# A change to a kernel

A Trainium2 kernel in raw Bass. Each change is traced through the code before it is run; then its result is given, and at the end why.

## The inputs

From the reference program:

~~~python
D_MODEL = 1024
BATCH = 1
SEQ = 1024
DEPTH = 1
GLA_HEADS = 4
GLA_DK = 64
GLA_DV = 128
GLA_QK_WIDTH = GLA_HEADS * GLA_DK
GLA_WIDTH = GLA_HEADS * GLA_DV
GATE_RANK = 16
GATE_NORMALIZER = 16.0
CHUNK = 64
CONV_WIDTH = D_MODEL // 2
CONV_GROUPS = 8
CONV_K = 3
MIX_WIDTH = GLA_WIDTH + CONV_WIDTH
D_FF = int(math.ceil(8 * D_MODEL / 3 / 256) * 256)
NORM_EPS = 1e-6
COL_Q = GLA_QK_WIDTH
COL_K = GLA_QK_WIDTH
COL_V = GLA_WIDTH
COL_G = GLA_WIDTH
COL_A = GATE_RANK
COL_CB = CONV_WIDTH
COL_CC = CONV_WIDTH
COL_CH = CONV_WIDTH
IN_COLS = COL_Q + COL_K + COL_V + COL_G + COL_A + COL_CB + COL_CC + COL_CH
CHUNK_2 = 128
A_WIDTH = D_MODEL
A_GROUPS = 8
A_GROUP_DIM = A_WIDTH // A_GROUPS
N_HEADS = 16
HEAD_DIM = 64
B_WIDTH = N_HEADS * HEAD_DIM
DILATED_PATTERNS = ((128, 1), (512, 4), (2048, 16))
BLOCK = 128
N_BRANCHES = 2
EPS = 1e-6
NEG_INF = -1e30
IN_COLS_2 = 3 * A_WIDTH + 4 * B_WIDTH + N_BRANCHES * D_MODEL
_drawn_inputs = setup_inputs
def setup_inputs(seed=0):
    out = dict(first_inputs(seed))
    for name, value in second_inputs(seed + 1).items():
        if name != "x":
            out[name + "_2"] = value
    return out
def setup_inputs(seed=0):
    import zlib
    import numpy as np
    out = dict(_drawn_inputs(seed))
    spreads = {}
    factors = {'b_gate': 8.0,
     'gla_norm_g': 6.447,
     'norm2_g': 4.673,
     'norm_f_g': 2.711,
     'b_s_2': 8.289,
     'g_v_2': 24.472}
    for name, (base, spread) in spreads.items():
        noise = np.random.default_rng([zlib.crc32(name.encode()), seed]).standard_normal(out[name].shape)
        drawn = base * np.exp(spread * noise) if base else spread * noise
        out[name] = __import__('jax').numpy.asarray(drawn.astype(out[name].dtype))
    for name, factor in factors.items():
        out[name] = (out[name] * factor).astype(out[name].dtype)
    return out
~~~

## The kernel

This version passes the check below. Parts that the changes do not touch are left out, as marked.

~~~python
import concourse.bass as bass
from concourse import mybir
from contextlib import ExitStack
import numpy as np
P = 128
D = 1024
S = 1024
KT = D // P
HALF = 512
EPS = 1e-6
GLA_HEADS, DK, DV, CHUNK, RANK = 4, 64, 128, 64, 16
NCH = S // CHUNK
NBLK = S // P
D_FF = 2816
HEADS, DH = 16, 64
PAIRS = HEADS // 2
# ... lines 17 to 19 left out
U_CONV = 13
# ... lines 21 to 31 left out
U_PA, U_PB, U_WO = 173, 181, 189
# ... lines 33 to 73 left out
class Unit:
    def __init__(self, c, reg=None, a=0):
        self.c, self.reg, self.a = c, reg, a
    def plus(self, n):
        return Unit(self.c + n, self.reg, self.a)
# ... lines 79 to 81 left out
    def count(self, n=0):
        return self.c + n if self.reg is None else self.reg * self.a + (self.c + n)
# ... lines 84 to 86 left out
class Pair:
    def __init__(self, off, reg=None):
        self.off, self.reg = off, reg
    def count(self, per, k):
        k += per * self.off
        return k if self.reg is None else self.reg * per + k
    def unit(self, m):
        c = U_ATT + 4 * self.off + m
        return Unit(c) if self.reg is None else Unit(c, self.reg, 4)
    def index(self, per=1, k=0):
        return self.count(per, k)
    def before(self):
        return Pair(self.off - 1, self.reg)
def after(pair, m):
    return (pair, 1) if m == 1 else (Pair(pair.off + 1, pair.reg), 0)
def steps_before(m):
    return 12 * (m // 2) + 4 * (m % 2)
def turns_before(m):
    return 4 * m
NORMED_FOR_TURN = (2, 4, 6, 6)
LATE_TURNS = ((0, 0), (3, 1), (0, 1), (1, 0)), ((1, 1), (2, 0), (2, 1), (3, 0))
LATE_BLOCKS = ((0, 0, 1, 3, 0), (0, 1, 1, 7, 3), (1, 0, 2, 4, 0)), ((0, 0, 2, 5, 1), (1, 0, 2, 6, 2))
# ... lines 109 to 125 stand in the diff
DVE_REST = "X1 u0 X2 u1 j0 j1 X3 j2 j3 j4 O l0 j5 X4 l1 X5 l2 X6 l3 X7"
def late_position(n):
    return (n + 4) % 8
V_TURNED = {"v0": 0, "v1": 0, "c0": 1, "c1": 1}
V_SPLIT = {"v0": 1, "v1": 1, "c0": 1, "c1": 2}
def steps(text, before=True, done=True, head=True, m=0, v_at=V_SPLIT):
    for x in text.split():
        kind, n = x[0], int(x[1:] or 0)
        if not ((kind in "topwlamduxj" and not before) or (kind in "Oy" and not done)
# ... lines 135 to 150 left out
def two_blocks(nc, xT, weights, vecs, gate_up, mix_w, mix_b, dist, logm, ident, out):
# ... lines 152 to 155 left out
    with ctx:
        at = {}
        top = (nc.sbuf_base + 63) // 64 * 64
        def place(name, cols, dt=f32, offset=None, rows=P):
            nonlocal top
            shape = [rows] + (list(cols) if isinstance(cols, (list, tuple)) else [cols])
            size = 4 * int(np.prod(shape[1:]))
            if offset is None:
                offset, top = top, top + (size + 63) // 64 * 64
            at[name] = offset
            return nc.alloc_sbuf_tensor_at(name, shape, dt, offset=offset)
        XH = place("x_hi", [KT, S], f32r)
        XL = place("x_lo", [KT, S], f32r)
        WK = place("work", [20, S])
        XR = place("residual", [KT, S])
        wk, xr = at["work"], at["residual"]
# ... lines 172 to 175 left out
        IDN = place("identity", P)
        ONES = place("ones", P)
        R = place("rstd", S)
        RT = place("rstd_tokens", [4, NBLK])
# ... lines 180 to 200 left out
        MIXED = [XR[:, 6], XR[:, 7], WK[:, U_V], WK[:, U_V + 1], WK[:, 13], WK[:, 14], WK[:, 15], WK[:, 19]]
        Q2 = place("att_q", S, f32, xr)
        K2 = place("att_k", S, f32, xr + 4096)
        VT = place("att_v", S, f32, xr + 8192)
        QS = place("att_q_split", S, f32r, xr + 12288)
        KH = place("att_k_hi", S, f32r, xr + 16384)
        KL = place("att_k_lo", S, f32r, xr + 20480)
        VHL = place("att_v_split", [2, NBLK, P], f32r, xr + 24576)
        VCL = place("att_v_classes", [2, NBLK, P], f32r, wk + 6 * 4096)
        DIST = place("distances", S, f32, wk)
        LOGM = place("log_counts", S, f32, wk + 4096)
        PB0 = place("att_p_early", [4, HALF], f32, wk + 2 * 4096)
        PB1 = place("att_p_late", [8, 2 * P], f32, wk + 4 * 4096)
        PHL = place("att_p_split", [2, 2, HALF], f32r, wk + 8 * 4096)
        Y = place("att_y", S, f32, wk + 10 * 4096)
        MXL = place("att_mixed", S, f32, wk + 11 * 4096)
# ... lines 217 to 224 stand in the diff
        GAB = place("att_gates", [2, S], f32, wk + 18 * 4096)
        XV, XHV, XLV = (t[:].rearrange("p (j e) s -> p e j s", e=2) for t in (XR, XH, XL))
        TX = place("x_sums_split", [3, 2, 4, HALF], f32r, wk)
        WRB = place("w_raw_b", [2, KT, P], f32, wk + 12 * 4096)
        WS = place("w_sums", [4, 4, P], f32, wk + 14 * 4096)
        GATE = WK[:, 16]
        UB = place("p1_p6", HALF, f32, wk + 19 * 4096)
        XSUM = place("x_sum", [4, HALF], f32, wk + 18 * 4096)
# ... lines 233 to 238 left out
        WKR = place("work_split", [20, S], f32r, wk)
        RAW_UP = place("gate_up_w", 2 * P, f32, wk + 14 * 4096, rows=6 * RANK)
        A_SPLIT = place("a_split", S, f32r, wk + 13 * 4096, rows=6 * RANK)
# ... lines 242 to 246 left out
        def by_class(t):
            return t.rearrange("p (a r) -> p r a", r=4)
        def in_turn(t):
# ... lines 250 to 255 stand in the diff
            return ctx.enter_context(nc.psum_tensor(name, shape, f32))
        PD = psum("dense", [P, 2, S])
        PA = psum("aux", [P, 4, HALF])
# ... lines 259 to 262 left out
        d_ya, d_yb = dram("kept_ya", KT), dram("kept_yb", KT)
# ... lines 264 to 274 left out
        w_hi, w_lo, mm_done, evac = sem("w_hi"), sem("w_lo"), sem("mm_done"), sem("evac")
# ... lines 276 to 296 left out
        q_hi, k_hi, q_lo, k_lo, bias = sem("q_hi"), sem("k_hi"), sem("q_lo"), sem("k_lo"), sem("bias")
        vt_step, v_hi, v_lo = sem("vt_step"), sem("v_hi"), sem("v_lo")
        s_ready, ttr, ex, rl, pn = sem("s_ready"), sem("ttr"), sem("ex"), sem("rl"), sem("pn")
        late_step, stat_moved = sem("late_step"), sem("stat_moved")
        tab_moved, tab_step = sem("tab_moved"), sem("tab_step")
        t_ready, ph, pl, pv, o_half, yh = (sem(n) for n in ("t_ready", "ph", "pl", "pv", "o_half", "yh"))
        g_act, ya_up, yb_up = sem("gate_act"), sem("ya_up"), sem("yb_up")
# ... lines 304 to 309 left out
        sp_ya = sem("sp_ya")
# ... lines 311 to 381 left out
        def _(sp):
            def load(u):
                if u.c >= 2:
                    sp.wait_ge(w_lo, u.count(-1))
                sp.dma_start(WR[:, u.slot].rearrange("p k c -> p (k c)"),
                             weights[where(u.c) if u.reg is None else u.count()]).then_inc(w_raw[u.slot], 16)
# ... lines 388 to 401 left out
            sp.dma_start(IDN[:], ident).then_inc(tab_in, 16)
# ... lines 403 to 532 left out
            sp.dma_start(MXL[:], d_mix[0]).then_inc(mx_in, 16)
# ... lines 534 to 552 left out
            sp.wait_ge(q_lo, 2 * HEADS)
            sp.wait_ge(k_lo, 2 * HEADS)
            sp.wait_ge(vt_step, 5 * PAIRS)
            for k in range(KT):
                if k == 3:
                    sp.wait_ge(s_ready, 24 * PAIRS)
# ... lines 559 to 561 left out
                sp.wait_ge(sp_ya, 16 * k + 16)
                sp.dma_start(XR[:, k % 6], d_ya[k]).then_inc(a_in[k % 6], 16)
# ... lines 564 to 596 left out
        def _(pool):
            def split(u):
# ... lines 599 to 602 left out
                last.then_inc(w_lo, 1)
# ... lines 604 to 611 left out
            for n, ks in enumerate(FIRST_W):
                pool.wait_ge(w_first, n + 1)
                pool.tensor_tensor(WL[:, 0, ks], WR[:, 0, ks], WH[:, 0, ks].bitcast(f32), ALU.subtract
                                   ).then_inc(*((w_lo, 1) if n else (w_lo_first, 1)))
            for t in (DIST_CLASS, LOGM_CLASS):
                pool.memset(t[:, 640:S], 0.0).then_inc(tab_step, 1)
            def cut_tables():
                for n, (table, classes) in enumerate(((DIST_ALL, DIST_CLASS), (LOGM_ALL, LOGM_CLASS))):
                    pool.tensor_copy(table[:, 6 * P:S], by_class(classes)[:, 0]).then_inc(tab_step, 1)
# ... lines 621 to 624 left out
                pool.tensor_tensor(LOGM_ALL[:, HALF:S], LOGM_ALL[:, HALF:S], FAR[:, HALF:S], ALU.add).then_inc(tab_step, 1)
# ... lines 626 to 646 left out
            def lo_half(p, i):
# ... lines 648 to 650 left out
                pool.tensor_tensor(WL[:, h // 2, at4], quarter(p, i), WH[:, h // 2, at4].bitcast(f32),
                                   ALU.subtract).then_inc(*((d_lo, 1) if i < 6 else (w_lo, 2)))
# ... lines 653 to 661 left out
            for q in range(V_DUOS):
                for i in range(7):
                    lo_half(DUOS + q, i)
                    if i == 2 and group(q) is not None:
                        mask(group(q))
            splits(U_ATT, 2)
# ... lines 668 to 685 stand in the diff
                pool.wait_ge(rs, 6 + t)
                for k in ENDED_BY_ACT[t]:
                    dst = XR[:, k, LAST[t]]
                    pool.tensor_tensor(dst, dst, R[:, LAST[t]], ALU.mult).then_inc(fin_pool, 1)
        @block.tensor
        def _(pe):
            def unit(u, H=XH, L=XL, nk=KT, ready=None, between=None, half=None, banks=None, freed=None):
                pe.wait_ge(w_hi, u.count(1))
                pe.wait_ge(w_lo, u.count(1))
                if u.c >= 2 and not banks:
                    pe.wait_ge(evac, u.count(-1))
                order = [(t, k) for t in range(2) for k in range(nk)]
                if ready:
                    order = [(t, k) for k in range(nk) for t in range(2)]
                if ready and banks:
                    order[:4] = (0, 0), (0, 1), (1, 0), (1, 1)
                for g, (t, k) in enumerate(order):
                    dst = PD[:, u.slot, t * HALF:(t + 1) * HALF]
                    if ready and t == 0:
                        pe.wait_ge(ready[0], ready[1] + k + 1)
                    if banks and k == 0:
                        for there in banks[t]:
                            pe.wait_ge(*there)
                    tok = slice(t * HALF, (t + 1) * HALF)
                    hi, lo = (H[k][:, tok], L[k][:, tok]) if isinstance(H, list) else (H[:, k, tok], L[:, k, tok])
                    pe.matmul(dst, WH[:, u.slot, k], hi, start=(k == 0), stop=False)
                    pe.matmul(dst, WH[:, u.slot, k], lo, start=False, stop=False)
                    last = pe.matmul(dst, WL[:, u.slot, k], hi, start=False, stop=(k == nk - 1))
                    if freed is not None and t == 1 and k < 3:
                        last.then_inc(freed, 1)
                    if t == 1 and k == nk - 1:
                        last.then_inc(mm_done, 1)
                    elif half is not None and k == nk - 1:
                        last.then_inc(half, 1)
                    if between:
                        between(g)
# ... lines 722 to 747 left out
            def q_part(k):
# ... lines 749 to 751 left out
                if k == 2:
                    pe.wait_ge(w_first, 2)
                    pe.wait_ge(w_lo, 1)
# ... lines 755 to 763 left out
            def rank_part(k):
                if k == 0:
                    pe.wait_ge(w_lo, 2)
# ... lines 767 to 812 left out
            def scores(j):
# ... lines 814 to 819 left out
                for b in range(NBLK):
                    tok = slice(b * P, (b + 1) * P)
                    for p in range(2):
                        rows = slice(p * DK, (p + 1) * DK)
# ... lines 824 to 865 left out
            def times(p, i, hi, lo, b, first):
                pe.wait_ge(*product(p, i, d_hi, w_hi))
                pe.wait_ge(*product(p, i, d_lo, w_lo))
# ... lines 869 to 955 left out
            for q in range(V_DUOS):
# ... lines 957 to 959 left out
                elif g is not None:
                    parts = dict(beside2=lambda: gating_transposes(g), beside5=lambda: mixing(g))
                pair_of_units(DUOS + q, **parts)
            def v_transposes(pair, q):
# ... lines 964 to 984 stand in the diff
                if sb and n == 0:
# ... lines 986 to 1000 stand in the diff
                dst = PA[:, bank, 0:2 * P if sb else (n + 1) * P]
                pe.matmul(dst, q, hi, start=True, stop=False)
# ... lines 1003 to 1019 stand in the diff
                    for b in range(4):
                        last = pe.transpose(PA[:, bank, b * P:(b + 1) * P],
                                            PB1[:, 2 * k + b // 2, b % 2 * P:(b % 2 + 1) * P], IDN[:])
                elif sb:
                    for at, (b, now) in enumerate(LATE_TURNS[k - 2]):
                        last = pe.transpose(PA[:, bank, at * P:(at + 1) * P], PB1[:, 4 + b, now * P:(now + 1) * P], IDN[:])
                else:
                    for b in range(k, 4):
                        last = pe.transpose(PA[:, bank, b * P:(b + 1) * P], PB0[:, b, k * P:(k + 1) * P], IDN[:])
                last.then_inc(t_ready, 1)
            def weigh_v(pair, m, k):
                base, sb, h = turns_before(m), m % 2, m // 2
# ... lines 1032 to 1053 stand in the diff
                def between(g):
                    for kind, n in steps(PE_STEPS[m % 2][g], before=bool(before), m=m, v_at=V_TURNED):
                        if kind == "s":
# ... lines 1057 to 1071 left out
            def rest(g):
# ... lines 1073 to 1098 left out
            def piece_of_last(m, t, between=None):
                u = Unit(U_WO + m)
                if t == 0:
                    pe.wait_ge(w_hi, u.count(1))
                    pe.wait_ge(w_lo, u.count(1))
# ... lines 1104 to 1133 left out
        def _(act):
            def split(u):
# ... lines 1136 to 1140 left out
                act.copy(WH[:, u.slot], WR[:, u.slot]).then_inc(w_hi, 1)
# ... lines 1142 to 1155 left out
            def rstd(n, dst=R[:], bank=0):
                act.wait_ge(spr, n)
                act.copy(dst, one(PA[:, bank:bank + 2])).then_inc(rs, 1)
# ... lines 1159 to 1161 left out
            for k in range(KT):
                act.wait_ge(x_in[k], 16)
                act.activation(XH[:, k], XR[:, k], ACT.Copy, scale=vec(V_G1 + k)).then_inc(xh, 1)
                if k == 0:
                    act.wait_ge(w_raw[0], 16)
                    for ks in FIRST_W:
                        act.copy(WH[:, 0, ks], WR[:, 0, ks]).then_inc(w_first, 1)
                if k == 5:
# ... lines 1170 to 1172 left out
                    act.copy(WH[:, 1, :, 0:RANK], WR[:, 1, :, 0:RANK]).then_inc(w_hi, 1)
# ... lines 1174 to 1178 left out
            for u in range(1, U_OUT):
                split(Unit(u + 2))
                if u == 2:
                    rstd(1)
                    act.wait_ge(a_there, 1)
                    for r in (0, 4 * RANK):
                        act.copy(A_SPLIT[r:r + 2 * RANK], WK[0:2 * RANK, 0]).then_inc(a_hi, 1)
# ... lines 1186 to 1250 left out
            def hi_part(k, src, scale=None):
                if scale is None:
                    act.copy(XH[:, k], src).then_inc(xh, 1)
# ... lines 1254 to 1271 left out
            def hi_sum(n, src, sums=0):
                act.wait_ge(t_sum, sums + n + 1)
                act.copy(TX[:, n, 0], src).then_inc(t_hi, 1)
            def hi_again(e, t, p=0):
# ... lines 1276 to 1278 left out
                for js in AGAIN_PARTS[0 if (e, t) == (0, 0) else 1]:
                    act.copy(XHV[:, e, js, tok], XV[:, e, js, tok]).then_inc(b_hi, 1)
            def hi_half(p, i):
# ... lines 1282 to 1285 left out
                if i in (0, 1, 3, 6):
                    act.wait_ge(w_sum, 4 * p + (0, 1, 3, 6).index(i) + 1)
# ... lines 1288 to 1292 left out
            def keep_p1(p):
                act.wait_ge(prod, 6 * p + 3)
                act.wait_ge(evac, units_before(p))
                act.copy(UB[:], bank(B1)).then_inc(p1_kept, 1)
# ... lines 1297 to 1303 left out
            def m_hi(t):
# ... lines 1305 to 1307 left out
                elif t == 6:
                    act.wait_ge(w_lo, U_DOWN)
# ... lines 1310 to 1316 left out
                act.copy(kept(t)[0], WK[:, 12 + t % 2]).then_inc(mh, 1)
# ... lines 1318 to 1364 left out
            act.copy(WH[:, u.slot], WR[:, u.slot]).then_inc(w_hi, 1)
# ... lines 1366 to 1396 left out
            def head_q(pair, h):
                act.wait_ge(q_in, pair.count(64, 32 * h + 32))
                act.activation(QS[:], Q2[:], ACT.Copy, scale=DH ** -0.5).then_inc(q_hi, 1)
            def head_k(pair, h):
                act.wait_ge(k_in, pair.count(64, 32 * h + 32))
                act.copy(KH[:], K2[:]).then_inc(k_hi, 1)
            def class_keys(pair, h):
                act.wait_ge(k_hi, pair.count(4, 2 * h + 1))
                if h or pair.reg is not None or pair.off:
                    act.wait_ge(s_ready, pair.count(24, 12 * h))
# ... lines 1407 to 1413 stand in the diff
                act.copy(to_classes(VTC[:]), in_turn(VT[:])).then_inc(vt_step, 1)
            def left_half(q):
                p = DUOS + q
                act.wait_ge(prod, 6 * p + 5)
                if is_qkv(q):
# ... lines 1419 to 1421 left out
                    act.copy(ONE[:, 0:HALF], bank(B1)).then_inc(p12, 1)
# ... lines 1423 to 1458 left out
            def tokens_first(g):
                if g:
                    act.wait_ge(mix_mm, g)
                for h in range(2):
                    act.wait_ge(v_tp, 2 * g + h + 1)
                    act.copy(VTOK[:, h * HALF:(h + 1) * HALF], PA[:, h]).then_inc(v_tc, 1)
# ... lines 1465 to 1487 left out
            for q in range(V_DUOS):
# ... lines 1489 to 1522 left out
                else:
# ... lines 1524 to 1526 left out
                    act.copy(WH[:, u.slot], WR[:, u.slot]).then_inc(w_hi, 1)
                    act.wait_ge(right_in, 16)
                    act.wait_ge(prod, 6 * p + 6)
                    act.copy(XHV[:, 0, :, HALF:S], RIGHT_IN[:]).then_inc(b_hi, 1)
# ... lines 1531 to 1533 left out
            def exp_block(pair, m, n):
                sb = m % 2
                act.wait_ge(ttr, pair.count(24, steps_before(m) + (late_position(n) if sb else n) + 1))
                if sb:
# ... lines 1538 to 1544 left out
                act.activation(GAP[:], GAP[:], ACT.Exp).then_inc(late_step, 1)
            def late_normed(pair, m, n):
                act.wait_ge(late_step, pair.count(18, 9 * (m // 2) + 7))
# ... lines 1548 to 1554 stand in the diff
                if sb and k >= 2:
                    dst, src = PHL[:, k % 2, 0].rearrange("p (g r m) -> p g r m", g=2, r=4), band_turned(bank)
                else:
                    lo = 0 if sb else k * P
                    dst, src = PHL[:, k % 2, 0, lo:HALF], PA[:, bank, lo:HALF]
# ... lines 1560 to 1566 stand in the diff
                if m < 2:
                    act.activation((AG, SBG)[m][:], PD[:, u.slot], ACT.Tanh, scale=0.5).then_inc(g_act, 1)
                else:
                    act.wait_ge(sp_t[m - 2], pair.count(16, 16 * 12))
                    act.wait_ge(evac, u.count(0))
                    act.activation(GAB[:, m - 2], PD[:, u.slot], ACT.Tanh, scale=0.5).then_inc(evac, 1)
            def store(pair, m):
# ... lines 1574 to 1582 stand in the diff
                    act.wait_ge(x_free, k + 1)
                else:
# ... lines 1585 to 1591 stand in the diff
                    act.wait_ge(sp_mx[3], 32)
                for kind, n in steps(ACT_STEPS[m % 2], bool(before), bool(done), head, m):
                    if kind == "e":
                        exp_block(pair, m, n)
                    elif kind == "p":
                        if n == 3 and is_last(pair, m):
                            gated_hi(0)
                        p_hi(*before, n)
                    elif kind == "O":
                        o_part(*done)
                    elif kind == "q":
                        head_q(*after(pair, m))
                    elif kind == "k":
                        act.wait_ge(s_ready, pair.count(24, steps_before(m) + 4))
# ... lines 1606 to 1610 left out
                    elif kind == "V" and m == 0:
# ... lines 1612 to 1616 left out
                    elif kind == "w":
                        split(pair.unit(m).plus(1))
                    elif kind == "a":
                        gate(*before)
                    elif kind == "d":
# ... lines 1622 to 1633 stand in the diff
            for kind, k in steps(ACT_REST):
                if kind == "O":
                    o_part(final, 2)
                elif kind == "p":
                    p_hi(final, 3, k)
                elif kind == "w":
                    split(Unit(U_PA + 1))
# ... lines 1641 to 1688 left out
            def copy_piece(t):
                act.wait_ge(spr, 7 + 2 * t)
                act.copy(R[:, LAST[t]], PA[:, 2, 0:len(LAST_BLOCKS[t]) * P]).then_inc(rs, 1)
# ... lines 1692 to 1714 left out
        def _(dve):
# ... lines 1716 to 1722 left out
            def add_square(n, first, dst, src=None):
# ... lines 1724 to 1727 left out
                else:
                    dve.wait_ge(acc, n)
                    dve.tensor_tensor(dst, dst, src, ALU.add).then_inc(acc, 1)
# ... lines 1731 to 1762 left out
            for k in range(KT):
                lo_part(k, XR[:, k], k + 1, vec(V_G1 + k))
                if k == 6:
                    dve.wait_ge(w_hi, 2)
                    dve.wait_ge(w_lo, 1)
                    dve.tensor_tensor(WH[:, 1, :, RANK:2 * RANK], WR[:, 1, :, 0:RANK],
                                      WH[:, 1, :, 0:RANK].bitcast(f32), ALU.subtract).then_inc(w_lo, 1)
# ... lines 1770 to 1791 left out
            def gla_gates(stage):
                for j in range(2):
                    q, k = WK[:, U_Q + j], WK[:, U_K + j]
                    E, Z, B = ZE[j], ZZ[j], ZB[j]
                    b3 = B.rearrange("p (c t) -> p c t", t=CHUNK)
                    e3 = E.rearrange("p (c t) -> p c t", t=CHUNK)
# ... lines 1798 to 1838 left out
            def gla_scores(h):
# ... lines 1840 to 1844 left out
                for half in range(2):
                    rows = slice(half * CHUNK, (half + 1) * CHUNK)
# ... lines 1847 to 1853 left out
            def gla_gate(h):
                O = MIXED[h]
# ... lines 1856 to 1861 left out
            for u in range(U_OUT):
                T, A = WK[:, TMP], WK[:, TMP + 1]
                c, part = (u - U_CONV) // 3, (u - U_CONV) % 3
# ... lines 1865 to 1874 left out
                elif part == 1:
                    O = MIXED[4 + c]
# ... lines 1877 to 1885 left out
                else:
                    O = MIXED[4 + c]
# ... lines 1888 to 1959 left out
            def m_lo(t):
                dve.wait_ge(mh, t + 1)
                hi, lo = kept(t)
# ... lines 1963 to 1999 left out
            for p in range(DUOS):
# ... lines 2001 to 2022 left out
                dve.tensor_tensor(up[:, left], UB[:], bank(B7), ALU.add).then_inc(joined, 1)
# ... lines 2024 to 2026 left out
                dve.tensor_tensor(GATE[:, right], UB[:], bank(B5), ALU.add).then_inc(evac, 2)
# ... lines 2028 to 2036 left out
            for n in range(3):
                for k in range(KT):
# ... lines 2039 to 2043 left out
                    if n == 2:
                        lo_part(k, XR[:, k], 24 + k + 1, GG[:, k:k + 1])
                        for t in range(2):
# ... lines 2047 to 2051 left out
                            else:
                                dve.wait_ge(acc, m - 1)
                                dve.tensor_tensor(dst, dst, WK[:, TMP + t], ALU.add).then_inc(acc, 1)
            mean_recip(3)
            V, U = RT[:, 0], RT[:, 3]
# ... lines 2057 to 2066 left out
            def head_bias(pair, h):
                dve.scalar_tensor_tensor(BH[:], DIST[:], VEC[:, bass.ds(pair.index(2, V_SL + h), 1)],
                                         LOGM[:], ALU.mult, ALU.add).then_inc(bias, 1)
            def head_q(pair, h):
                dve.wait_ge(q_hi, pair.count(2, h + 1))
                dve.scalar_tensor_tensor(QS[DH:P], Q2[DH:P], DH ** -0.5, QS[DH:P].bitcast(f32),
                                         ALU.mult, ALU.subtract).then_inc(q_lo, 1)
# ... lines 2074 to 2078 left out
            def class_keys(pair, h):
# ... lines 2080 to 2082 left out
                dve.tensor_copy(to_classes(KLC[:]), in_turn(KL[:].bitcast(f32))).then_inc(k_lo, 1)
# ... lines 2084 to 2124 left out
            for q in range(V_DUOS):
# ... lines 2126 to 2141 left out
                dve.tensor_tensor(UB[:], UB[:], bank(B6), ALU.add).then_inc(joined, 1)
                dve.wait_ge(sp_t[1], puts(q))
                dve.wait_ge(joined, 4 * p + 1)
                dve.tensor_tensor(TWO[:, right], UB[:], bank(B7), ALU.add).then_inc(joined, 1)
                dve.wait_ge(joined, 4 * p + 2)
                dve.tensor_tensor(TWO[:, right], TWO[:, right], bank(B5), ALU.add).then_inc(joined, 1)
# ... lines 2148 to 2158 left out
                dve.tensor_tensor(TWO[:, left], UB[:], bank(B7), ALU.add).then_inc(joined, 1)
                if q == 0:
                    weight_sums(p + 1, 1)
                if g is not None:
                    dve.wait_ge(mix_mm, g + 1)
                    dve.tensor_tensor(XR[:, g].rearrange("p (b t) -> p b t", t=P),
                                      PA[:, 2:4].rearrange("p a (b t) -> p (a b) t", t=P),
                                      MIXES[:, g % 2, 1].unsqueeze(1).to_broadcast([P, NBLK, P]),
                                      ALU.add).then_inc(mixed, 1)
# ... lines 2168 to 2172 left out
                dve.wait_ge(sp_t[0], puts(q))
                dve.tensor_tensor(ONE[:, right], UB[:], bank(B5), ALU.add).then_inc(evac, 2)
            gated_pair(V_DUOS - 1)
# ... lines 2176 to 2182 stand in the diff
                dve.wait_ge(s_ready, pair.count(24, base + at + 1))
                dve.sem_inc(turns, 1)
                if sb:
# ... lines 2186 to 2191 left out
                dve.tensor_tensor_reduce(out=dst, in0=src, in1=table, scale=-1.0, scalar=3.0e38, op0=ALU.add, op1=ALU.min,
                                         accum_out=least).then_inc(ttr, 1)
            def normed(pair, m, b):
                p = PB0[:, b, 0:(b + 1) * P]
                dve.wait_ge(ex, pair.count(24, steps_before(m) + b + 1))
# ... lines 2197 to 2209 left out
            def late_shares(pair, m):
# ... lines 2211 to 2215 left out
                dve.tensor_tensor(SHARE[:], total[:, 0], total[:, 1], ALU.add).then_inc(late_step, 1)
# ... lines 2217 to 2220 left out
            def late_normed(pair, m, n):
                if n == 0:
                    dve.wait_ge(late_step, pair.count(18, 9 * (m // 2) + 7))
# ... lines 2224 to 2230 stand in the diff
                    src = band_turned(bank)
                else:
                    at = slice(0 if sb else k * P, HALF)
                    hi, lo, src = PHL[:, k % 2, 0, at], PHL[:, k % 2, 1, at], PA[:, bank, at]
                dve.tensor_tensor(lo, src, hi.bitcast(f32), ALU.subtract).then_inc(pl, 1)
            def o_out(pair, m):
                h, sb = m // 2, m % 2
# ... lines 2238 to 2247 stand in the diff
                if m < 2:
                    T, u = (AG[:], SBG[:])[m], pair.unit(m)
                    dve.wait_ge(g_act, pair.count(2, m + 1))
                    dve.wait_ge(evac, u.count(0))
                    dve.scalar_tensor_tensor(T, T, 1.0, PD[:, u.slot], ALU.add, ALU.mult).then_inc(evac, 1)
            def stage(pair, m, before=None, done=None, head=True):
                if m == 1 and not done:
                    dve.wait_ge(sp_mx[3], 32)
                for kind, n in steps(DVE_STEPS[m % 2], bool(before), bool(done), head, m):
# ... lines 2257 to 2270 left out
                    elif kind == "b":
                        dve.wait_ge(ttr, pair.count(24, steps_before(m) + 8))
# ... lines 2273 to 2277 left out
                    elif kind == "K":
                        class_keys(pair, m // 2)
                    elif kind == "m":
                        gate(*before)
                    elif kind in "vc":
# ... lines 2283 to 2289 stand in the diff
            for kind, k in steps(DVE_REST):
                if kind == "O":
                    o_out(final, 2)
# ... lines 2293 to 2304 left out
            dve.wait_ge(evac, U_PA)
# ... lines 2306 to 2313 left out
            for k in range(KT):
# ... lines 2315 to 2318 left out
                dve.scalar_tensor_tensor(T, src, 1.0, PD[:, u.slot], ALU.add, ALU.mult).then_inc(evac, 1)
                dve.wait_ge(evac, u.c + 1)
                dve.tensor_tensor(XR[:, k], XR[:, k], T, ALU.add).then_inc(m1, 1)
                dve.wait_ge(m1, k + 1)
                lo_part(k, XR[:, k], 40 + k + 1, 0.5)
            for k in range(KT):
# ... lines 2325 to 2330 left out
                if k < KT - 2:
                    dve.wait_ge(mm_done, u.c + 1)
                    dve.tensor_tensor(XR[:, k], PD[:, u.slot], src, ALU.add).then_inc(evac, 1)
# ... lines 2334 to 2339 left out
            def result(t, m):
                tok, c = LAST[t], (0, HALF, 0)[t]
                dve.wait_ge(last_half, 2 * t + m - 5)
                dve.tensor_tensor(XR[:, m, tok], PD[:, (U_WO + m) % 2, c:c + len(LAST_BLOCKS[t]) * P],
                                  WK[:, TMP + (LD_X + m) % 2, tok], ALU.add).then_inc(evac, 1)
# ... lines 2345 to 2422 left out
    count = sum(((d % r == 0) & (d <= w)).astype(np.float64) for w, r in ((128, 1), (512, 4), (2048, 16)))
    count = count * (d >= 0)
# ... lines 2425 to 2440 left out
~~~

## The check

Each version is built for the chip and then run in the instruction-level simulator with its race detector on. The run must end, and the outputs must be finite and agree with the reference within bounds. A version can fail by a data race, a semaphore race, a deadlock, NaN or inf, wrong values, a read of memory that it has not written, or a refusal by the build. The simulator fills memory that was never written with NaN and refuses most reads of bytes that still belong to an earlier tile.

## Change 1, to the kernel above

~~~diff
--- before.py
+++ after.py
@@ -109,17 +109,17 @@
 def is_last(pair, m):
     return pair.reg is None and pair.off == PAIRS - 1 and m == 3
 PE_STEPS = [
-    "//s0///s1///t0 t1//s2 o0 o1 t2/t3/s3///o2 o3 v0 v1",
-    "s4/s5/t0 s6/s7 s0//s1 t1/s2/s3/o0/t2 o1//t3////o2 o3 c0 c1",
+    "s0//s1////s2//s3/t0/t1//o0 t2 t3 o1//o2 o3/v0 v1",
+    "/s4/s5/s6//s7 t0 s0/s1/s2/t1 s3/o0/t2///o1 t3 o2//o3 c0 c1",
 ]
 PE_STEPS = [x.split("/") for x in PE_STEPS]
 ACT_STEPS = [
-    "c1 O x V Q e0 K p0 p1 e1 j6 j7 w p2 p3 a d e2 e3",
-    "a v0 v1 w O e4 p0 e5 e6 e7 e0 e1 p1 e2 e3 p2 k p3 q y c0 d",
+    "c1 V O Q a d x K j6 j7 e0 p0 p1 w e1 p2 p3 e2 e3",
+    "O v0 v1 w a d e4 e5 e6 p0 e7 e0 e1 p1 e2 e3 p2 k q p3 y c0 z",
 ]
 DVE_STEPS = [
-    "u0 c1 r0 u1 j0 j1 j2 j3 j4 j5 r1 O l0 l1 r2 n0 K l2 l3 r3 m n1 n2 n3",
-    "v0 v1 r4 r5 r6 r7 l0 r0 r1 O r2 r3 l1 m l2 k l3 b q c0",
+    "r0 O u0 c1 r1 u1 r2 j0 j1 j2 r3 j3 j4 j5 l0 n0 l1 K l2 l3 m n1 n2 n3",
+    "v0 v1 r4 O r5 r6 r7 r0 r1 l0 r2 r3 l1 m b l2 k l3 q c0",
 ]
 PE_REST = "/////t0/t1//o0 t2//o1 t3//o2//o3//".split("/")
 ACT_REST = "X1 x X2 O X3 w j6 p0 j7 X4 p1 a X5 p2 X6 p3 X7"
@@ -217,8 +217,8 @@
         BH = place("att_bias", S, f32, wk + 14 * 4096)
         KHC = place("att_k_hi_classes", S, f32r, wk + 12 * 4096)
         KLC = place("att_k_lo_classes", S, f32r, wk + 13 * 4096)
-        OT = place("att_o_half", HALF, f32, wk + 15 * 4096)
-        QSC = place("att_q_classes", HALF, f32r, wk + 15 * 4096 + 2048)
+        OT = place("att_o_half", S, f32, wk + 15 * 4096)
+        QSC = place("att_q_classes", [2, HALF], f32r, wk + 2 * 4096 + 1024)
         VTC = place("att_v_by_class", S, f32, wk + 18 * 4096)
         AG = place("att_a_gate", S, f32, wk + 16 * 4096)
         SBG = place("att_b_gate", S, f32, wk + 17 * 4096)
@@ -250,6 +250,10 @@
             return t.rearrange("p (a r) -> p a r", r=4)
         def to_classes(t):
             return t.rearrange("p (r a) -> p a r", r=4)
+        def turn_bank(late, k):
+            return k % 2 if late else 2
+        def late_o(rows):
+            return PA[rows, 2:4]
         def class_rows(t):
             return t.rearrange("p (r a) -> p r a", r=4)
         def psum(name, shape):
@@ -668,18 +672,26 @@
             def stage(pair, m, before=None, done=None, head=True):
                 if before:
                     split(pair.unit(m).plus(1))
+                if m % 2 and done:
+                    sum_y(*done)
                 if m == 1 and done:
                     gate_y(done[0])
                 if m == 3:
                     pool.wait_ge(evac, pair.unit(0).count(1))
                     pool.wait_ge(mx_in, pair.count(16, 16))
                     pool.tensor_tensor(MXL[:], MXL[:], AG[:], ALU.mult).then_inc(ya_up, 1)
+            def sum_y(pair, m):
+                h = m // 2
+                pool.wait_ge(yh, pair.count(4, m + 1))
+                hi, lo = (OT[0:DH].rearrange("p (r e a) -> p e r a", r=4, e=2)[:, e] for e in range(2))
+                pool.tensor_tensor(by_class(Y[h * DH:(h + 1) * DH, HALF:S]), hi, lo, ALU.add).then_inc(yb_up, 1)
             def gate_y(pair):
-                pool.wait_ge(yh, pair.count(4, 4))
+                pool.wait_ge(yb_up, pair.count(3, 2))
                 pool.wait_ge(evac, pair.unit(1).count(1))
                 pool.tensor_tensor(Y[:], Y[:], SBG[:], ALU.mult).then_inc(yb_up, 1)
             all_stages(pool, stage)
             split(Unit(U_PA + 1))
+            sum_y(Pair(PAIRS - 1), 3)
             gate_y(Pair(PAIRS - 1))
             splits(U_PA + 2, UNITS - U_PA - 2)
             for t in range(3):
@@ -964,21 +976,22 @@
                 if q == 0:
                     pe.wait_ge(v_in, pair.count(16, 16))
                     pe.wait_ge(vt_step, pair.count(5, 1))
+                    pe.wait_ge(ttr, pair.count(24, 4))
                 for b in range(4):
                     i = 4 * q + b
-                    last = pe.transpose(PA[:, q, b * P:(b + 1) * P], VT[:, i * P:(i + 1) * P], IDN[:])
+                    last = pe.transpose(PA[:, 1 - q, b * P:(b + 1) * P], VT[:, i * P:(i + 1) * P], IDN[:])
                 last.then_inc(vt_step, 1)
             def v_class_transposes(pair, q):
                 if q == 0:
                     pe.wait_ge(ttr, pair.count(24, steps_before(1) + 8))
                 for b in range(4):
                     i = 4 * q + b
-                    last = pe.transpose(PA[:, q, b * P:(b + 1) * P], VTC[:, i * P:(i + 1) * P], IDN[:])
+                    last = pe.transpose(PA[:, 2 * q, b * P:(b + 1) * P], VTC[:, i * P:(i + 1) * P], IDN[:])
                 last.then_inc(vt_step, 1)
             def score_chunk(pair, m, n):
                 base, sb = steps_before(m), m % 2
                 at = late_position(n) if sb else n
-                bank = 0 if sb and at % 2 else 2
+                bank = 0 if sb and at % 2 else 1
                 if at == 0 and sb == 0:
                     pe.wait_ge(q_lo, pair.count(4, m + 1))
                     pe.wait_ge(k_lo, pair.count(4, m + 1))
@@ -986,15 +999,15 @@
                     pe.wait_ge(q_lo, pair.count(4, m + 1))
                     pe.wait_ge(k_hi, pair.count(4, m + 1))
                     pe.wait_ge(k_lo, pair.count(4, m + 1))
-                if m == 1 and at == 1:
-                    pe.wait_ge(v_lo, pair.count(4, 1))
+                if m == 1 and at < 2:
+                    pe.wait_ge(v_lo, pair.count(4, at + 1))
                 if at >= 1 + sb:
                     pe.wait_ge(ttr, pair.count(24, base + at - sb))
                 elif sb and at == 0:
                     pe.wait_ge(ttr, pair.count(24, base))
                 if sb and n < 4:
                     keys = slice(2 * n * P, (2 * n + 2) * P)
-                    q, hi, lo = QSC[:, n * P:(n + 1) * P], KHC[:, keys], KLC[:, keys]
+                    q, hi, lo = QSC[:, n // 2, n % 2 * P:(n % 2 + 1) * P], KHC[:, keys], KLC[:, keys]
                 else:
                     keys = slice((n - 1) * P if sb else 0, (n + 1) * P)
                     q, hi, lo = QS[:, n * P:(n + 1) * P], KH[:, keys], KL[:, keys]
@@ -1003,17 +1016,19 @@
                 pe.matmul(dst, q, lo, start=False, stop=True).then_inc(s_ready, 1)
             def turn_p(pair, m, k):
                 base, sb = turns_before(m), m % 2
-                bank = k % 2 if sb else 1
+                bank = turn_bank(sb, k)
                 if sb:
                     pe.wait_ge(pn, pair.count(20, 10 * (m // 2) + 4 + NORMED_FOR_TURN[k]))
                     if k >= 2:
                         pe.wait_ge(late_step, pair.count(18, 9 * (m // 2) + 9))
-                    if m == 1 and k < 2:
-                        pe.wait_ge(v_lo, pair.count(4, 3 + k))
+                    if k == 1 and not is_last(pair, m):
+                        pe.wait_ge(ttr, pair.count(24, steps_before(m) + 12))
+                    if m == 1 and k == 0:
+                        pe.wait_ge(v_lo, pair.count(4, 3))
                 elif k == 0:
                     pe.wait_ge(pn, pair.count(20, 10 * (m // 2) + 4))
-                    if m == 0:
-                        pe.wait_ge(v_lo, pair.count(4, 2))
+                    if m or pair.reg is not None or pair.off:
+                        pe.wait_ge(yh, pair.count(4, m))
                 if k >= 1 + sb:
                     pe.wait_ge(pl, pair.count(16, base + k - sb))
                 if sb and k < 2:
@@ -1032,22 +1047,24 @@
                 pe.wait_ge(pl, pair.count(16, base + k + 1))
                 if k == 0 and (m or pair.reg is not None or pair.off):
                     pe.wait_ge(yh, pair.count(4, m))
+                if k == 0 and m == 1:
+                    pe.wait_ge(v_lo, pair.count(4, 4))
                 if not sb:
                     dst = PA[:, 3, k * P:HALF]
                     pe.matmul(dst, VHL[:, h, k], PHL[:, k % 2, 0, k * P:HALF], start=(k == 0), stop=False)
                     last = pe.matmul(dst, VHL[:, h, k], PHL[:, k % 2, 1, k * P:HALF], start=False, stop=(k == 3))
                 elif k < 2:
                     for b in range(4):
-                        r = 2 * k + b // 2
-                        for e in range(2):
-                            last = pe.matmul(PA[:, 3, r * P:(r + 1) * P], VCL[:, h, 2 * r + b % 2],
-                                             PHL[:, k % 2, e, b * P:(b + 1) * P],
-                                             start=(k == 0 and b == 0 and e == 0), stop=False, skip_group_check=True)
+                        dst = PA[:, 2 + k].rearrange("p (c e a) -> p c e a", c=2, e=2)[:, b // 2]
+                        last = pe.matmul(dst, VCL[:, h, 4 * k + b], PHL[:, k % 2, :, b * P:(b + 1) * P],
+                                         start=(b == 0), stop=False, skip_group_check=True)
                 else:
                     for g, part, n, i, b in LATE_BLOCKS[k - 2]:
-                        for e in range(2):
-                            p = PHL[:, k % 2, e].rearrange("p (g r m) -> p g r m", g=2, r=4)[:, g, :, 32 * part:32 * (part + n)]
-                            last = pe.matmul(class_rows(PA[:, 3])[:, :, 32 * b:32 * (b + n)], VHL[:, h, i], p,
+                        p = PHL[:, k % 2].rearrange("p e (g r m) -> p g e r m", g=2, r=4)[:, g]
+                        for x in range(2):
+                            dst = PA[:, 2 + x].rearrange("p (c e a) -> p e c a", c=2, e=2)
+                            last = pe.matmul(dst[:, :, :, 32 * b:32 * (b + n)], VHL[:, h, i],
+                                             p[:, :, 2 * x:2 * x + 2, 32 * part:32 * (part + n)],
                                              start=False, stop=False, skip_group_check=True)
                 last.then_inc(pv, 1)
             def stage(pair, m, before=None, **have):
@@ -1407,7 +1424,8 @@
                 act.copy(to_classes(KHC[:]), in_turn(KH[:].bitcast(f32))).then_inc(k_hi, 1)
             def class_queries(pair, h):
                 act.wait_ge(q_lo, pair.count(4, 2 * h + 1))
-                act.copy(to_classes(QSC[:]), in_turn(QS[:, HALF:S].bitcast(f32))).then_inc(q_lo, 1)
+                act.copy(QSC[:, :, 0:2 * P].rearrange("p x (y a) -> p a x y", y=2),
+                         QS[:, HALF:S].bitcast(f32).rearrange("p (a x y) -> p a x y", x=2, y=2)).then_inc(q_lo, 1)
             def class_values(pair):
                 act.wait_ge(v_in, pair.count(16, 16))
                 act.wait_ge(sp_t[0], pair.count(16, 16 * 12))
@@ -1548,7 +1566,7 @@
                 act.activation(PB1[:, n], PB1[:, n], ACT.Copy, scale=SHARE[:, n:n + 1]).then_inc(late_step, 1)
             def p_hi(pair, m, k):
                 base, sb = turns_before(m), m % 2
-                bank = k % 2 if sb else 1
+                bank = turn_bank(sb, k)
                 act.wait_ge(t_ready, pair.count(16, base + k + 1))
                 if k >= 2:
                     act.wait_ge(pv, pair.count(16, base + k - 1))
@@ -1560,7 +1578,13 @@
                 act.copy(dst, src).then_inc(ph, 1)
             def o_part(pair, m):
                 act.wait_ge(pv, pair.count(16, turns_before(m) + 4))
-                act.copy(OT[0:DH], PA[DH:P, 3]).then_inc(o_half, 1)
+                if m % 2:
+                    dst, src = OT[0:DH].rearrange("p (x c) -> p x c", x=2), late_o(slice(DH, P))
+                else:
+                    dst, src = OT[0:DH, 0:HALF], PA[DH:P, 3]
+                    if m:
+                        act.wait_ge(yb_up, pair.count(3, 1))
+                act.copy(dst, src).then_inc(o_half, 1)
             def gate(pair, m):
                 u = pair.unit(m)
                 act.wait_ge(mm_done, u.count(1))
@@ -1574,9 +1598,9 @@
                 if m >= 2:
                     act.wait_ge(evac, pair.unit(m).count(1))
                     act.dma_start((d_ga, d_gb)[m - 2][pair.index()], GAB[:, m - 2]).then_inc(sp_t[m - 2], 16)
-                if m == 2:
-                    act.wait_ge(ya_up, pair.count(1, 1))
-                    act.dma_start(d_ya[pair.index()], MXL[:]).then_inc(sp_ya, 16)
+            def store_mixed_gated(pair):
+                act.wait_ge(ya_up, pair.count(1, 1))
+                act.dma_start(d_ya[pair.index()], MXL[:]).then_inc(sp_ya, 16)
             def gated_hi(k):
                 act.wait_ge(a_in[k % 6], 16 * (k // 6 + 1))
                 if k < 3:
@@ -1585,7 +1609,7 @@
                     act.wait_ge(mm_done, U_PA)
                 hi_part(k, XR[:, k % 6], 0.5)
             def store_y(pair):
-                act.wait_ge(yb_up, pair.count(1, 1))
+                act.wait_ge(yb_up, pair.count(3, 3))
                 act.dma_start(d_yb[pair.index()], Y[:]).then_inc(sp_x, 16)
             def stage(pair, m, before=None, done=None, head=True):
                 if m == 1 and not done:
@@ -1622,12 +1646,14 @@
                         store(*before)
                     elif kind == "y" and m == 1:
                         store_y(done[0])
+                    elif kind == "z" and m == 3:
+                        store_mixed_gated(pair)
                     elif kind in "vc":
                         if kind == "v" and n == 0 and done:
                             act.wait_ge(pv, pair.count(16, 0))
                         act.wait_ge(vt_step, pair.count(5, n + (2 if kind == "v" else 4)))
                         act.copy((VHL if kind == "v" else VCL)[:, :, 4 * n:4 * n + 4, 0:DH].rearrange("p h b d -> p b h d"),
-                                 PA[:, n].rearrange("p (b h d) -> p b h d", h=2, d=DH)).then_inc(v_hi, 1)
+                                 PA[:, 1 - n if kind == "v" else 2 * n].rearrange("p (b h d) -> p b h d", h=2, d=DH)).then_inc(v_hi, 1)
             act.preload_act_table(ACT.Exp)
             all_stages(act, stage)
             final = Pair(PAIRS - 1)
@@ -2176,7 +2202,7 @@
             def biased(pair, m, n):
                 base, sb = steps_before(m), m % 2
                 at = late_position(n) if sb else n
-                bank = 0 if sb and at % 2 else 2
+                bank = 0 if sb and at % 2 else 1
                 if n == 0 and sb == 0:
                     dve.wait_ge(bias, pair.count(2, m // 2 + 1))
                     dve.sem_inc(turns, 1)
@@ -2224,7 +2250,7 @@
                 dve.tensor_scalar(PB1[:, n], PB1[:, n], SHARE[:, n:n + 1], None, ALU.mult).then_inc(pn, 1)
             def p_lo(pair, m, k):
                 base, sb = turns_before(m), m % 2
-                bank = k % 2 if sb else 1
+                bank = turn_bank(sb, k)
                 dve.wait_ge(ph, pair.count(16, base + k + 1))
                 if sb and k >= 2:
                     hi, lo = (PHL[:, k % 2, e].rearrange("p (g r m) -> p g r m", g=2, r=4) for e in range(2))
@@ -2238,10 +2264,12 @@
                 dve.wait_ge(o_half, pair.count(4, m + 1))
                 if m == 0:
                     dve.wait_ge(sp_x, pair.count(16, 16 * KT))
-                y, o, rest = Y[h * DH:(h + 1) * DH, sb * HALF:(sb + 1) * HALF], PA[0:DH, 3], OT[0:DH]
                 if sb:
-                    y, o, rest = by_class(y), class_rows(o), class_rows(rest)
-                dve.tensor_tensor(y, o, rest, ALU.add).then_inc(yh, 1)
+                    rest = OT[0:DH].rearrange("p (x c) -> p x c", x=2)
+                    dve.tensor_tensor(rest, late_o(slice(0, DH)), rest, ALU.add).then_inc(yh, 1)
+                else:
+                    dve.tensor_tensor(Y[h * DH:(h + 1) * DH, 0:HALF], PA[0:DH, 3], OT[0:DH, 0:HALF], ALU.add
+                                      ).then_inc(yh, 1)
             def gated_lo(k):
                 lo_part(k, XR[:, k % 6], 32 + k + 1, 0.5)
             def gate(pair, m):
@@ -2283,7 +2311,7 @@
                         dve.wait_ge(v_hi, pair.count(4, n + (1 if kind == "v" else 3)))
                         blk = (VHL if kind == "v" else VCL)[:, :, 4 * n:4 * n + 4].rearrange("p h b d -> p b h d")
                         dve.tensor_tensor(blk[:, :, :, DH:P],
-                                          PA[:, n].rearrange("p (b h d) -> p b h d", h=2, d=DH),
+                                          PA[:, 1 - n if kind == "v" else 2 * n].rearrange("p (b h d) -> p b h d", h=2, d=DH),
                                           blk[:, :, :, 0:DH].bitcast(f32), ALU.subtract).then_inc(v_lo, 1)
             all_stages(dve, stage)
             final = Pair(PAIRS - 1)
~~~

### Trace

1. The diff, hunk by hunk.
- Step strings: PE, ACT and DVE orders change; ACT gains `z`; PE late `t0` moves ahead of `s0`.
- `OT` grows to `S` columns; `QSC` becomes `[2, HALF]` at `wk + 2 * 4096 + 1024`.
- New `turn_bank` (early bank 2, late `k % 2`) and `late_o` (`PA[rows, 2:4]`).
- Pool: new `sum_y`; `yb_up` now counts 3 per pair.
- `v_transposes`: banks `1 - q`, new wait on `ttr`; class transposes: banks `2 * q`.
- `score_chunk`: bank 2 becomes 1; `v_lo` waits; `QSC` index.
- `turn_p`: new `ttr` and `yh` waits; `v_lo` waits altered.
- `weigh_v`: late output spans banks 2 and 3, hi and lo in separate columns.
- ACT: `class_queries`, `p_hi`, `o_part`, the `d_ya` store (`z`), `store_y`, v/c banks.
- DVE: `biased`, `p_lo`, `o_out`, v/c banks.

2. `QSC` bytes. Row x starts at wk + 8192 + 1024 + 2048x, and 256 columns are written: wk+9216..10240 and wk+11264..12288. These are columns 256..511 of `PB0[:, 0]` and `PB0[:, 1]`. `normed` uses `PB0[:, b, 0:(b + 1) * P]`, so row 0 uses columns 0..127 and row 1 columns 0..255. There is no overlap. The unused tail ends at wk+13312 and is never touched. The layout holds too: source column 4a+2x+y goes to `QSC[:, x, y*128 + a]`, and class n = 2x+y is read at `[n // 2, n % 2 * P]`. ACT `Q` rewrites it after `O`, whose `pv` wait covers earlier PE scores, since matmuls complete in program order.

3. `OT` now fills wk+61440..65536, the former `OT` plus `QSC`; `AG` starts at 65536. The space total is unchanged.

4. `yb_up` counts. Pool order: m=3 `sum_y` (pair, 1) gives 3p+1; the next pair's m=1 `sum_y` (pair, 3) gives 3p+2; `gate_y` gives 3p+3. The waits `count(3, 1)`, `count(3, 2)` and `count(3, 3)` match. After the loop, `sum_y(Pair(7), 3)` gives 23 and `gate_y` gives 24. One engine increments.

5. Is `OT` reused safely? `o_part` (pair, 2) waits `yb_up >= 3p+1`, after `sum_y` read it. `o_part` (pair, 0) has no such wait (`if m:`), although `sum_y` (pair-1, 3) reads `OT`. In ACT stage m=1 the order is `... y c0 z`, and `y` is `store_y(done[0])`, which waits `yb_up >= 3(p-1)+3`. `O` for (pair, 0) runs in stage m=2 if `done` lags two stages. `final` with `o_part(final, 2)` in the rest, and pool `sum_y(*done)` at odd m needing an odd `done`, both give a lag of two. So `y` precedes it and closes it. A late `o_part` (pair, 1) in stage 3 overwrites what DVE `o_out` (pair, 0) read: its `pv` wait follows `weigh_v` k=0, which waits `yh >= 4p+1`. Closed.

6. Deadlock at ACT `O` (pair, 2)? It sits in stage 0 of the next pair and needs `sum_y` (pair, 1) from pool stage 3, which needs DVE `O` of stage 3. All of these are earlier. Early `turn_p` k=0 in stage m+1 waits `yh >= 4p+m`, which is `o_out` of m-1, run in DVE stage m+1. The parity needs care: a stage m handles `before`, so the stage-0 string carries turns of a late `before`, with `t0` after `s3`, and the stage-1 string carries early turns, with `t0` after `s7`.

7. Early `t0` of (p, 0) in stage 1 needs `yh >= 4p`: DVE `v0 v1 r4 O`. `r4` needs `s4`, issued before; `O` needs ACT `O`, first in its string, which needs `pv` from the previous PE stage. No cycle. That wait also frees banks 2 and 3 of the late output before the transpose writes bank 2.

8. Bank 1, late `t1`. The late turns of (p, m) run in the next even stage, where `s0..s3` use bank 1. The wait is `ttr >= steps_before(m) + 12`: for m=1, 4+12 = 16 = the end of stage 2's `r3` (12+4). For m=3, 16+12 = 28 = the next pair's 4. All four reads are done. It is skipped for the last pair, where `pn` covers the late scores.

9. Bank 0, late `t0`. For m=1 it waits `v_lo >= 4p+3` (`c0`, bank 0). For m=3 the late scores of stage 3 in bank 0 are covered by `pn`.

10. Bank 1, `s0` at the start of an even stage. The previous odd stage wrote bank 1 at positions at = 0, 2, 4, 6; at=6 is n=2. `s0` with sb=0, at=0 has no `ttr` wait. It waits `q_lo >= 4p+m+1`, raised by DVE `q`, which follows `r2 r3` in the DVE string. Closed through DVE order and its completion increment.

11. Odd stage after an even one. m=1: `s4` (bank 1, filled by `v0`) waits `v_lo >= 1`; `s5` (bank 0, `v1`) waits `v_lo >= 2`. m=3: `s4` writes bank 1, last holding late `t3` of (p, 1), and `s5` writes bank 0 (`t2`). PE ran `o2 o3` earlier, waiting on `pl`, which follows `ph`. Closed. The same covers `v0 v1`, with the new `ttr >= 24p+4` for pair 0.

12. Bank 2, class transposes, at PE stage 1's end: `o3 c0 c1`. `c0` waits `ttr >= 12` of the pair, so bank 0 is free; `c1` writes bank 2 after `o3` waited on `pl` for `t3`. `c1` is read by ACT and DVE in stage 2. The next writer is late `weigh_v` k=0 of (p, 1), which waits `v_lo >= 4p+4`. ACT `c1` is first and DVE `c1` fourth, after `r0 O u0`; nothing there needs `o0`.

13. Late `weigh_v` k=1 writes bank 3, the early output; k=0 waited `yh >= 4p+m`, so it is read. The written-bits: `start=(b == 0)` clears each bank once. b=0 writes class c=0, b=1 adds, b=2 finds clear bits and overwrites c=1, b=3 adds. This is the idiom of the Trainium skill's "PSUM — Partial Sum Buffer": the first flag on the first matmul only, with disjoint columns. Shapes agree: dst [2, 128] against the moving [2, 128]; for k ≥ 2, [2, 2, 32n] on both sides, at most 256 columns in one bank. Class r = 2x+c matches `p[:, :, 2x:2x+2]`.

14. Output layout. The column is x*512 + c*256 + e*128 + a = r*256 + e*128 + a, as `sum_y` reads it with `(r e a)`. DVE adds in place with one PSUM input. ACT reads rows 64..127 first and DVE waits `o_half`. Pool's two SBUF inputs both start at partition 0; its output for h=1 starts at 64, as DVE's did. Whether the build allows that shift on GpSimd, the Trainium skill does not say. `Y` against the `d_yb` store: `sum_y` (p, 1) follows `yh >= 4p+2`, after `o_out` (p, 0) waited `sp_x`.

15. `z`. The `steps` filter is partly left out, so its handling of `z` is not traced. At stage 3's end ACT waits `ya_up >= p+1`, raised in pool stage 3, which needs only earlier work. ACT now runs `a d` near the start of even stages; `a` writes `GAB[:, 0]` for before m=2 in stage 3, aliasing `VTC`. `V` in the next stage 0 waits `sp_t[0]`; in stage 3, `a` follows `O`, whose `pv` wait follows the `c` transposes. `AG` rewriting in stage 1 follows `z`. The `MXL` reload lines are left out.

16. Weighing. No fault follows from the printed lines. The riskiest new access is `turn_p` k=1 into bank 1, closed by `pe.wait_ge(ttr, pair.count(24, steps_before(m) + 12))`; next is `OT` reuse, closed by `store_y`'s wait. Residual risk lies in unseen lines and the Pool partition shift. The forecast is a pass.

Verdict before the run: it passes the check (chance of passing: 62 in 100).

### Result

The version failed with a data race.

~~~text
RaceCondition: Serialization hazard (Pool instruction with Q7 core 4 writing SBUF partitions 64-79 then Pool instruction with Q7 core 0 writing SBUF partitions 64-79): the earlier instruction is Pool instruction #433 and engine Pool is only synchronized with Pool instructions through #431 when the current instruction issues; two Q7 cores both reading, or both writing, the same 16 SBUF partitions at the same time can corrupt data and hang the Pool engine (seen on trn2 hardware). Make the Pool engine wait for the earlier instruction's completion before it issues the current one.
Earlier instruction:
I-1652 :  PL TensorTensor out=[dt.float32r@w_lo_55_set+1536:[[2048, 128], [1, 512]]] in=[dt.float32@w_raw_53_set+1536:[[2048, 128], [1, 512]], dt.float32@w_hi_54_set+1536:[[2048, 128], [1, 512]]] op=AluOpType.subtract  update:S[w_lo]++1
Current instruction:
I-1656 :  PL TensorTensor wait:S[yh]>=R[Pool_tmp_1653] out=[dt.float32@att_y_93_set+66048:[[1024, 64], [1, 4], [4, 128]]] in=[dt.float32@att_o_half_98_set:[[1024, 64], [256, 4], [1, 128]], dt.float32@att_o_half_98_set+128:[[1024, 64], [256, 4], [1, 128]]] op=AluOpType.add  update:S[yb_up]++1
~~~

## Trying a fix

I-1652, Pool #433, is the last subtract of `split`: its output starts at partition 0, so core 4 writes 64-79. I-1656 is `sum_y` with m=3: offset 66048 = 64*1024 + 512 puts its output at partition 64, so core 0 writes 64-79. Cores count from the operand's start. In stage m=1 `sum_y(*done)` directly follows `split(pair.unit(m).plus(1))`, and its only wait, on `yh`, does not cover that split. The new `sum_y` sets this off. A repair must wait for the split's own `w_lo`; moving `OT` to partition 64 would leave core 0 there. The unit differs by caller, so the wait belongs at the calls. `sum_y(Pair(PAIRS - 1), 3)` has the same slip. Afterwards `gate_y` already waits on `yb_up`; with m=1 outputs start at 0.

~~~diff
--- before.py
+++ after.py
@@ -674,4 +674,6 @@
                     split(pair.unit(m).plus(1))
                 if m % 2 and done:
+                    if m == 1:
+                        pool.wait_ge(w_lo, pair.unit(m).plus(1).count(1))
                     sum_y(*done)
                 if m == 1 and done:
@@ -692,4 +694,5 @@
             all_stages(pool, stage)
             split(Unit(U_PA + 1))
+            pool.wait_ge(w_lo, Unit(U_PA + 1).count(1))
             sum_y(Pair(PAIRS - 1), 3)
             gate_y(Pair(PAIRS - 1))
~~~

After a unit's split `w_lo` stands at `u.count(1)`, the count PE already waits for, so both waits cover the split just issued. Pool waits only for its own earlier work, so no new cycle of waits arises, and no storage changes. The return to partition 0 is covered by `gate_y`, which waits for `yb_up` at 3p+2. The remaining risk is a second fault, hidden so far, in the reordered stages or in left-out lines; a pass is more likely. Chance of passing: 79 in 100.

The patched version passed the check.

The run bears out both the cause and the patch: the two `w_lo` waits cure the fault by holding `sum_y` until the split before it has completed. They give up the overlap of that split's tail with the add. Passing `sum_y` the unit and waiting there would serve as well. The try's "A repair must wait" is too strong: giving this add to DVE would also remove the pair of Pool instructions that the message names. Neither hunk ran alone, so the second is not proven to be needed; the patched version was not run on a chip.

## Why change 1 failed

The deciding rule comes from the message: two Q7 cores must not both read, or both write, the same 16 SBUF partitions at once. Here the two writes go to different tensors. The Trainium skill's "GPSIMD Engine Reference" says that consecutive Pool instructions are no barrier between cores. Before the change there was no such add: PE summed the hi and lo products in PSUM, and DVE wrote the late half of `Y`. The instructions printed in Pool's `stage` all started at partition 0. On a chip, the message reports, the overlap can corrupt data and hang the engine; no chip run is shown here.

The trace in hindsight. Step 14 saw that the output for h=1 starts at 64. It asked only whether the build allows that and leaned on a DVE precedent. It did not ask whether Pool's queue order separates `sum_y` from its neighbours, and no step looked at what Pool issues just before it. Step 16 listed the shift as residual risk without tracing it. Its "No fault follows from the printed lines" did not hold, because `split` and `sum_y` stand there, in `stage` and again after the loop, with no wait on `w_lo` between them. The subtract inside `split` is in left-out lines; that its output starts at partition 0 is read from the message.

Two other statements need correcting. Step 1's "PE late `t0` moves ahead of `s0`" is false: the late `t0`, in the even string, stays behind `s0`, and the odd string's `t0` is an early turn that already preceded `s0`. Step 8's "skipped for the last pair" is too wide: `is_last` also asks for `m == 3`, so the last pair's m=1 keeps the wait.

To carry over. When an op is added to Pool or moved onto it, count the Q7 cores of each operand from its start partition. Where two Pool instructions that may run at the same time have different cores reading, or different cores writing, the same 16 partitions, the later one must be made to wait for the earlier one's completion, even where the tensors differ.
